# A change to a kernel

A Trainium2 kernel in raw Bass. Each change is traced through the code before it is run; then its result is given, and at the end why.

## The inputs

From the reference program:

~~~python
D_MODEL = 1024
BATCH = 1
SEQ = 256
DEPTH = 2
HEAD_DIM = 64
ROPE_THETA = 10000.0
RET_HEADS = 4
RET_DK = 64
RET_DV = 64
RET_CHUNK = 128
SWA_Q_HEADS = 6
SWA_KV_HEADS = 2
SWA_WINDOW = 128
SWA_BLOCK = 128
MLA_HEADS = 6
MLA_Q_RANK = 384
MLA_KV_RANK = 256
MLA_NOPE = 64
MLA_ROPE = 32
MLA_V = 64
MLA_BLOCK = 128
RET_W = RET_HEADS * RET_DV
SWA_W = SWA_Q_HEADS * HEAD_DIM
MLA_W = MLA_HEADS * MLA_V
D_MIX = RET_W + SWA_W + MLA_W
IN_SIZES = (
    RET_HEADS * RET_DK,
    RET_HEADS * RET_DK,
    RET_W,
    RET_W,
    SWA_Q_HEADS * HEAD_DIM,
    SWA_KV_HEADS * HEAD_DIM,
    SWA_KV_HEADS * HEAD_DIM,
    MLA_Q_RANK,
    MLA_KV_RANK,
    MLA_ROPE,
)
IN_COLS = sum(IN_SIZES)
N_EXPERTS = 16
N_GROUPS = 4
EXPERTS_PER_GROUP = N_EXPERTS // N_GROUPS
TOP_K = 2
D_EXPERT = 256
DEEPNORM_ALPHA = (2 * DEPTH) ** 0.25
DEEPNORM_BETA = (8 * DEPTH) ** -0.25
LN_EPS = 1e-5
RMS_EPS = 1e-6
NEG_INF = -1e30
N_HEADS = 8
N_KV_HEADS = 2
GQA_GROUP = N_HEADS // N_KV_HEADS
def setup_inputs(seed=0):
    out = dict(first_inputs(seed))
    for name, value in second_inputs(seed + 1).items():
        if name != "x":
            out[name + "_2"] = value
    return out
def setup_inputs(seed=0):
    import zlib
    import numpy as np
    out = dict(_drawn_inputs(seed))
    spreads = {}
    factors = {'ret_gn_w': 8.0,
     'swa_sinks': 8.0,
     'mla_q_norm_w': 5.607,
     'mla_kv_norm_w': 5.541,
     'b_gate_2': 8.0,
     'attn_sink_2': 23.925}
    for name, (base, spread) in spreads.items():
        noise = np.random.default_rng([zlib.crc32(name.encode()), seed]).standard_normal(out[name].shape)
        drawn = base * np.exp(spread * noise) if base else spread * noise
        out[name] = __import__('jax').numpy.asarray(drawn.astype(out[name].dtype))
    for name, factor in factors.items():
        out[name] = (out[name] * factor).astype(out[name].dtype)
    return out
~~~

## The kernel

This version passes the check below. Parts that the changes do not touch are left out, as marked.

~~~python
import numpy as np
import concourse.bass as bass
from concourse import mybir
from contextlib import ExitStack
F32 = mybir.dt.float32
F32R = mybir.dt.float32r
I32 = mybir.dt.int32
ACT = mybir.ActivationFunctionType
ALU = mybir.AluOpType
AX = mybir.AxisListType
P = 128
T = 256
NC = T // P
D = 1024
DK = D // P
DEPTH = 2
# ... lines 17 to 27 left out
NE, FE = 16, 256
# ... lines 29 to 34 left out
RING = 3
# ... lines 36 to 38 left out
S1_UQ, S1_UKV, S1_RQ, S1_OUT = 6, 8, 10, 14
S1 = S1_OUT + 4
# ... lines 41 to 63 left out
def _constants():
# ... lines 65 to 99 left out
    for w in POOLS:
        lo, hi = np.clip(t - w // 2, 0, T), np.clip(t + w // 2, 0, T)
# ... lines 102 to 117 left out
def job_table(jobs):
    at, count, release = {}, {}, []
    for n, (name, signal) in enumerate(jobs):
        at.setdefault(name, n)
        count[signal] = count.get(signal, 0) + 1
        release.append((signal, count[signal]))
    return at, release
AT1, RELEASE1 = job_table(JOBS1)
# ... lines 126 to 131 stand in the diff
    def after(self, l, n):
        return l * self.per_layer + (n + self.first)
def program(nc, a, out):
    ctx = ExitStack()
    with ctx:
        def sb(name, shape, dt=F32):
            return ctx.enter_context(nc.sbuf_tensor("sb_" + name, shape, dt))
        def signal(name, per_layer=0, first=0):
            return Signal(ctx.enter_context(nc.semaphore(name)), per_layer, first)
# ... lines 141 to 147 left out
        lat_hi = sb("lat_hi", [P, 5, T], F32R)
        lat_lo = sb("lat_lo", [P, 5, T], F32R)
        act_hi, act_lo = lat_hi[:, 0:2, :], lat_lo[:, 0:2, :]
        last_hi, last_lo = lat_hi[:, 2:4, :], lat_lo[:, 2:4, :]
        zero = sb("zero", [1, 512], F32R)
# ... lines 153 to 160 stand in the diff
        sinks2 = sb("sinks2", [P, DEPTH, AH])
        nsink = sb("nsink", [P, 2 * AH])
        rbias = sb("rbias", [P, 16])
        poolw = sb("poolw", [P, 4, P])
        half = sb("half", [P, 16])
        rw = sb("rw", [P, DK * NE + 16])
# ... lines 167 to 171 left out
        with ExitStack() as turn:
            proj = turn.enter_context(nc.sbuf_tensor("sb_proj", [P, NC, IN2], F32))
            arena = turn.enter_context(nc.sbuf_tensor("sb_arena", [P, 11584], F32))
        unit_work = sb("unit_work", [P, 2 * NC * FE])
# ... lines 176 to 182 stand in the diff
        pair_y = [tuple((y[:, p % 2, :] if p < PAIRS - 2 else late[p % 2]) for y, late in ((y_hi, xs_out[0]), (y_lo, xs_out[1])))
                  for p in range(PAIRS)]
        xg = sb("xg", [P, 2, DK, 8 * CAP])
        of_slot = [lat_hi[:, p, :] if p < 5 else lat_lo[:, p - 5, :] for p in range(PAIRS)]
        xg_flat = xg[:, :, :, :].rearrange("p h k n -> p (h k n)")
        moe = [None] * MOE_RING + [xg[:, 1, 4 * i:4 * i + 4, :].rearrange("p k n -> p (k n)") for i in range(MOE_FIRST)]
        for slots, own in ((RAW_SLOT, slabs[0:3]), (WHI_SLOT, slabs[3:6]), (WLO_SLOT, slabs[6:9])):
# ... lines 190 to 195 stand in the diff
        ident = c("ident")
        def carve(start):
# ... lines 198 to 222 left out
        normed = proj[:, :, GB:GB + D]
        by_k = lambda t: t.rearrange("p (k q) -> p k q", k=DK)
# ... lines 225 to 250 left out
        lrstd = take(2)
        scores = take(32).rearrange("p (c e) -> p c e", c=NC)
        biased = take(32).rearrange("p (c e) -> p c e", c=NC)
        order = take(32).rearrange("p (g n) -> p g n", g=8)
        gscore, ghot = take(8), take(8)
        hot = take(32).rearrange("p (c e) -> p c e", c=NC)
# ... lines 257 to 262 left out
        bank = [ctx.enter_context(nc.psum_tensor(f"bank{i}", [P, 512], F32)) for i in range(8)]
        TPB = 4
# ... lines 265 to 267 left out
        def ybank(ch, n):
            return bank[2 * ch + n]
# ... lines 270 to 273 left out
        x_in = [signal(f"x_in{ch}") for ch in range(NC)]
        ident_in, block_in, block2_in = signal("ident_in"), signal("block_in"), signal("block2_in")
        cols_in, small_in, zero_set, set_up = signal("cols_in"), signal("small_in"), signal("zero_set"), signal("set_up")
# ... lines 277 to 282 stand in the diff
        moe_in = [signal(f"moe_in{i}", 16 * moe_uses(i)) for i in range(MOE_RING + MOE_FIRST)]
        F = {}
        for name, n, first in (
            ("x_ready", 4, 2), ("cols", 1, 0), ("cur", 1, 0), ("opT", 8, 0), ("op_hi", 4, 0), ("op_lo", 4, 0),
            ("blk_c0", 5, 0), ("proj", 10, 0), ("ss_raw", 4, 0), ("ssq", 1, 0), ("rstd", 1, 0), ("latT", 3, 0),
            ("lat_hi", 3, 0), ("lat_lo", 3, 0), ("mla_q", 4, 0), ("mla_kv", 8, 0),
            ("sk2", 1, 0), ("mla_rot", 1, 0), ("ret_rot", 1, 0),
            ("job", len(JOBS1), 0), ("copied", 23, 0), ("masked", 12, 0), ("weighted", 4, 0),
# ... lines 291 to 298 stand in the diff
            ("y_hi", 2 * PAIRS, 0), ("y_lo", 2 * PAIRS, 0), ("y", 4, 0), ("turned", 4, 0), ("xT2", 4, 0),
        ):
            F[name] = signal("f_" + name, n, first)
# ... lines 302 to 315 left out
        def slab_number(base, per_layer, l, j):
            return l * per_layer + (j + base)
        def halves(buffers, first, second):
            return [[t[:, o:o + n] for t in buffers] for o, n in ((0, first), (HALF, second))]
        def split_hi(act, raw_count, number, slot, first=HALF, second=HALF, parts=(0, 1)):
            for i, (r, h) in enumerate(halves((raw[slot], whi[slot]), first, second)):
                if i not in parts:
                    continue
                if i == 0:
                    act.wait_ge(slab_done.sem, number + 1)
# ... lines 326 to 337 left out
        def moe_done(engine, l, s, layers_ago=0):
            done = F["done_b" if s % 2 else "done_a"]
# ... lines 340 to 351 left out
        def _(sp):
# ... lines 353 to 400 left out
                    sp.dma_start(table[:, i, :], a[name][bass.ds(l, 1), :].to_broadcast([P, D])).then_inc(F["table"].sem, 16)
# ... lines 402 to 430 left out
                expert_slab(MOE_FIRST + XT_SLOT, lambda: sp.wait_ge(F["logit"].sem, F["logit"].after(l, 8)))
                for i, name in enumerate(("ln2_g", "ln2_b")):
                    sp.wait_ge(F["ln1"].sem, F["ln1"].after(l, 4))
                    sp.dma_start(table[:, i, :], a[name][bass.ds(l, 1), :].to_broadcast([P, D])).then_inc(F["table"].sem, 16)
# ... lines 435 to 460 left out
            for l in range(DEPTH):
# ... lines 462 to 480 left out
                if l == DEPTH - 1:
                    sp.wait_ge(G["gate_in"].sem, G["gate_in"].after(l, 8))
                    sp.dma_start(table[:, 0, :], a["final_norm_2"].rearrange("(o n) -> o n", o=1).to_broadcast([P, D])).then_inc(block2_in.sem, 16)
                ffn(l, S2_FFN2, a["ffn2_w1_2"], a["ffn2_w3_2"], a["ffn2_w2_2"])
            for ch in range(NC):
                for nh, done in enumerate((final_a, final_d) if ch == 0 else (final_d, final_a)):
                    sp.wait_ge(done.sem, ch + 1)
                    cols_of = slice(512 * nh, 512 * nh + 512)
                    sp.dma_start(out[0, ch * P:ch * P + P, cols_of], normed[:, ch, cols_of]).then_inc(stored.sem, 16)
            sp.wait_ge(stored.sem, 64)
        @block.gpsimd
        def _(pool):
            nc.gpsimd.memset(half[:], -0.5)
            nc.gpsimd.memset(zero[:].bitcast(F32), 0.0).then_inc(zero_set.sem, 1)
            pool.sem_inc(lo_made.sem, 2 * RING)
            pool.sem_inc(slab_done.sem, RING)
            pool.sem_inc(F["done_a"].sem, MOE // 2)
            pool.sem_inc(F["done_b"].sem, MOE // 2)
            nc.gpsimd.memset(rw[:, DK * NE:], 0.0)
            small_loads = (
# ... lines 501 to 503 left out
                (rbias[:], a["router_bias"].rearrange("(o n) -> o n", o=1).to_broadcast([P, 16])),
                (rw[:, 0:DK * NE].rearrange("p (k n) -> p k n", k=DK), a["router_w"].rearrange("(k p) n -> p k n", p=P)),
            )
            for ch in range(NC):
# ... lines 508 to 514 stand in the diff
                pool.dma_start(dst, src).then_inc(small_in.sem, 16)
            pool.wait_ge(small_in.sem, 16 * len(small_loads))
            pool.sem_inc(set_up.sem, 1)
            pool.wait_ge(lo_made.sem, 2 * S1_UQ + 2 * RING)
            pool.dma_start(per_block[:], a["constants"][:, COMMON:COMMON + PER_BLOCK]).then_inc(block_in.sem, 16)
            def rotate(x1, x2, cos, sin, t1, t2):
                tt = nc.gpsimd.tensor_tensor
                tt(t1, x1, sin, ALU.mult)
                tt(t2, x2, sin, ALU.mult)
                pool.drain()
                tt(x1, x1, cos, ALU.mult)
                tt(x2, x2, cos, ALU.mult)
                pool.drain()
                tt(x1, x1, t2, ALU.subtract)
                tt(x2, x2, t1, ALU.add)
                pool.drain()
            def heads(view, h, d, tab, n):
                return view.rearrange("p (h d) -> p h d", d=d)
            for l in range(DEPTH):
                pool.wait_ge(F["ssq"].sem, F["ssq"].after(l, 1))
                nc.gpsimd.tensor_tensor(mla_rstd, ssq, half[:, 0:4], ALU.pow).then_inc(F["rstd"].sem, 1)
                pool.wait_ge(F["proj"].sem, F["proj"].after(l, 6))
# ... lines 537 to 540 left out
                pool.drain()
                pool.sem_inc(F["sk2"].sem, 1)
                pool.wait_ge(F["mla_q"].sem, F["mla_q"].after(l, 4))
                pool.wait_ge(F["mla_kv"].sem, F["mla_kv"].after(l, 8))
# ... lines 545 to 554 left out
                pool.drain()
                pool.sem_inc(F["mla_rot"].sem, 1)
                pool.wait_ge(F["proj"].sem, F["proj"].after(l, 8))
# ... lines 558 to 563 left out
                pool.sem_inc(F["ret_rot"].sem, 1)
                pool.wait_ge(F["ret_var"].sem, F["ret_var"].after(l, 1))
                nc.gpsimd.tensor_tensor(gn[:, 16:24], gn[:, 8:16], half[:, 0:8], ALU.pow).then_inc(F["ret_rstd"].sem, 1)
# ... lines 567 to 572 stand in the diff
            for ch in range(NC):
                pool.wait_ge(F["x_ready"].sem, F["x_ready"].after(DEPTH, 2 * ch - 2))
                pool.sem_inc(G["x_ready"].sem, 1)
            def rms(l, stage):
                pool.wait_ge(G["ss"].sem, G["ss"].after(l, stage + 1))
# ... lines 578 to 580 left out
            pool.wait_ge(G["ss"].sem, G["ss"].after(0, 1))
            nc.gpsimd.tensor_tensor(rms2[:, 1:2], ss2[:, 1:2], half[:, 0:1], ALU.pow).then_inc(G["rstd"].sem, 1)
            for l in range(DEPTH):
# ... lines 584 to 586 left out
                pool.wait_ge(G["proj"].sem, G["proj"].after(l, 4))
# ... lines 588 to 596 left out
                pool.drain()
                pool.sem_inc(G["rot"].sem, 1)
# ... lines 599 to 603 left out
        def _(pe):
            pe.wait_ge(zero_set.sem, 1)
            pe.wait_ge(ident_in.sem, 16)
            def wait(S, name, l, n):
                pe.wait_ge(S[name].sem, S[name].after(l, n))
# ... lines 609 to 641 left out
                    i.then_inc(S["opT"].sem, 1)
            def kept_busy(times, n, src, b=TPB):
                for _ in range(times):
                    nc.tensor.matmul(bank[b][:, 0:n], ident, src, start=True, stop=True)
# ... lines 646 to 689 left out
            def open_residual(ch, halves_of=range(2)):
                for nh in halves_of:
                    nc.tensor.matmul(ybank(ch, nh)[:, :], c("alpha"), x[:, ch, 512 * nh:512 * nh + 512], start=True, stop=False)
# ... lines 693 to 712 left out
            class Jobs:
# ... lines 714 to 721 left out
                def done(self, i):
# ... lines 723 to 732 left out
            for l in range(DEPTH):
# ... lines 734 to 756 left out
                if l == 0:
                    kept_busy(5, P, ident)
                x_transposed(0)
                if l == 0:
                    block1(0, 0, x_ready((0, 2), (0, 2)), first_half=True)
# ... lines 762 to 769 stand in the diff
                    o = CQ + t * P
                    for ch in range(NC):
                        i = nc.tensor.transpose(bank[4 + t // 2][:, (t % 2) * T + ch * P:(t % 2) * T + ch * P + P], proj[:, ch, o:o + P], ident)
# ... lines 773 to 778 left out
                for h in range(2):
# ... lines 780 to 789 left out
                    i.then_inc(slab_done.sem, 1)
# ... lines 791 to 887 left out
                for tiles, ready in (((2, 3), 2), ((0, 1), 5)):
                    wait(F, "mix_lo", l, ready)
                    for ch in range(NC):
                        for t in tiles:
                            tok = slice(ch * P, ch * P + P)
# ... lines 893 to 933 stand in the diff
                def count(out, last):
                    nc.tensor.matmul(out, ones, hot[:, 0, :], start=True, stop=False)
                    return nc.tensor.matmul(out, last, hot[:, 1, :], start=False, stop=True)
# ... lines 937 to 943 stand in the diff
                    to = in_slot[:, ch, 8 * half:8 * half + 8, :].rearrange("p e n -> p (e n)")
# ... lines 945 to 959 stand in the diff
                        gather(0, k, gather_bank(k), 1).then_inc(F["gathered"].sem, 1)
                def expert_slabs(s):
                    for n in (s, s + 1):
                        slot, use = moe_place(n)
                        pe.wait_ge(moe_in[slot].sem, moe_in[slot].after(l, 16 * (use + 1)))
                    return [moe[moe_place(n)[0]] for n in (s, s + 1)]
                streams = (slice(0, CAP), slice(CAP, P))
                done = ("done_a", "done_b")
                def pair_up(p):
# ... lines 969 to 972 left out
                    for h in range(2):
                        w = expert_slabs(up_slab(p, h))
                        for k in range(4):
# ... lines 976 to 979 left out
                            for e, r in enumerate(streams):
# ... lines 981 to 983 left out
                                if k == 3:
                                    i.then_inc(F[done[e]].sem, 1)
# ... lines 986 to 1026 left out
                def scatter(p, ch, nh):
                    wait(F, "y_lo", l, 2 * p + nh + 1)
                    hi, lo = (y[:, 512 * nh:512 * nh + 512] for y in pair_y[p])
# ... lines 1030 to 1118 left out
            for l in range(DEPTH):
# ... lines 1120 to 1136 left out
                        i.then_inc(G["opT"].sem, 1)
# ... lines 1138 to 1232 left out
                        i.then_inc(G["opT"].sem, 1)
# ... lines 1234 to 1250 left out
                for i in range(4):
                    h, nh = i // 2, i % 2
                    hi, lo = ((lat_hi, lat_lo), (op_hi, op_lo))[h]
# ... lines 1254 to 1265 left out
        def _(act):
            def wait(S, name, l, n):
                act.wait_ge(S[name].sem, S[name].after(l, n))
# ... lines 1269 to 1273 left out
            def units_hi(S, l, base, per_layer, j0, count, n0, col, more=True, second=lambda: None):
# ... lines 1275 to 1279 left out
                def silu(u, last_slab, chunks=range(NC)):
                    for ch in chunks:
# ... lines 1282 to 1285 left out
                        nc.scalar.activation(sg[:, ch, :], bank[HB + ch][:, 0:FE], ACT.Silu,
                                             scale=1.0 if col is None else col(ch)).then_inc(S["sg"].sem, 1)
# ... lines 1288 to 1313 left out
            for l in range(DEPTH):
# ... lines 1315 to 1381 left out
                for h in range(2):
                    act.wait_ge(slab_done.sem, slab_number(0, S1, l, S1_UQ + h) + 1 + RING)
                    for ch in range(NC):
                        nc.scalar.activation(proj[:, ch, MQ + 288 * h:MQ + 288 * h + 288], bank[2 + 4 * h + ch][:, 0:288], ACT.Copy,
                                             scale=mla_rstd[:, ch:ch + 1]).then_inc(F["mla_q"].sem, 1)
# ... lines 1387 to 1404 left out
                for n, h in enumerate(MLA_ORDER):
                    wait(F, "job", l, AT1["T_mla"] + n + 1)
                    nc.scalar.activation(mla_t[0:MD, h:h + MH + 1:MH, :], bank[4 + (AT1["T_mla"] + n) % 4][0:MD, :].rearrange("p (n t) -> p n t", n=2),
                                         ACT.Copy).then_inc(F["copied"].sem, 1)
# ... lines 1409 to 1416 left out
                act.drain()
# ... lines 1418 to 1424 left out
                def routing_out(n):
                    wait(F, "opT", l, 4 + n + 1)
                    ch, h = n // 2, n % 2
                    nc.scalar.activation(xT[:, 4 * h:4 * h + 4, ch * P:ch * P + P], bank[4 + n][:, :].rearrange("p (k t) -> p k t", k=4),
                                         ACT.Copy).then_inc(F["xT_a"].sem, 1)
                def logit_out(ch):
                    wait(F, "logit", l, 4 * ch + 4)
# ... lines 1432 to 1446 stand in the diff
                    wait(F, "gathered", l, k + 1)
                    nc.scalar.activation(xg[:, 0, k, :], gather_bank(k)[:, :], ACT.Copy).then_inc(F["xg_a"].sem, 1)
# ... lines 1449 to 1455 left out
                def down_hi(p, nh):
# ... lines 1457 to 1462 left out
                    nc.scalar.activation(pair_y[p][0][:, 512 * nh:512 * nh + 512], bank[6 + nh][:, :], ACT.Copy).then_inc(F["y_hi"].sem, 1)
                with act.If(size > CAP):
                    for n in range(4):
                        wait(F, "turned", l, n + 1)
                        ch, h = n // 2, n % 2
                        nc.scalar.activation(xT2[:, 4 * h:4 * h + 4, ch * P:ch * P + P], bank[4 + n][:, :].rearrange("p (k t) -> p k t", k=4),
                                             ACT.Copy).then_inc(F["xT2"].sem, 1)
# ... lines 1470 to 1480 left out
                    act.sem_inc(F["xT2"].sem, 4)
# ... lines 1482 to 1496 left out
            for l in range(DEPTH):
# ... lines 1498 to 1503 left out
                def operand_hi_k(stage, banks=TPB):
                    for n in range(4):
                        wait(G, "opT", l, (0, 4, 12)[stage] + n + 1)
                        for k in range(2):
                            t = 2 * n + k
                            i = nc.scalar.activation(op_hi[:, t, :], bank[banks + n][:, k * T:k * T + T], ACT.Copy,
                                                     scale=cur2[:, 8 * stage + t:8 * stage + t + 1])
# ... lines 1511 to 1629 left out
        def _(dve):
            tt, ts, stt = nc.vector.tensor_tensor, nc.vector.tensor_scalar, nc.vector.scalar_tensor_tensor
            def wait(S, name, l, n):
                dve.wait_ge(S[name].sem, S[name].after(l, n))
# ... lines 1634 to 1637 left out
            def slab_is_done(number):
                dve.wait_ge(slab_done.sem, number + 1 + RING)
# ... lines 1640 to 1673 left out
            def scaled_lo(ch, halves_of=range(2)):
                for h in halves_of:
                    dve.wait_ge(part_hi.sem, 2 * ch + h + 1)
                    for k in range(4):
                        if k == 2:
                            dve.wait_ge(G["op_hi"].sem, G["op_hi"].after(0, 2 * ch + h + 1))
# ... lines 1680 to 1693 left out
            for l in range(DEPTH):
                if l == 0:
                    for h, (made, lo) in enumerate(((first_hi, first_lo), (hi_made, lo_made))):
                        dve.wait_ge(made.sem, 1)
                        tile_of = slice(512 * h, 512 * h + 512)
                        tt(wlo[0][:, tile_of], raw[0][:, tile_of], whi[0][:, tile_of].bitcast(F32), ALU.subtract).then_inc(lo.sem, 1)
                        operand_lo_c(F, l, h, TPB, ((0, h),))
                    lo1(0, 0, (1,))
                operand_lo_c(F, l, 2, TPB, ((1, 0), (1, 1)))
                for j in range(1 if l == 0 else 2, 6):
                    if j < RING:
# ... lines 1705 to 1711 stand in the diff
                    layer_columns(0, VECTORS2, cur2, 7 * DEPTH).then_inc(G["cur"].sem, 1)
                dve.wait_ge(set_up.sem, 1)
# ... lines 1714 to 1719 stand in the diff
                ts(ssq[:, 0:2], ss_raw1[:, 0:2], 1.0 / 384, RMS_EPS, ALU.mult, ALU.add)
                ts(ssq[:, 2:4], ss_raw1[:, 2:4], 1.0 / 256, RMS_EPS, ALU.mult, ALU.add).then_inc(F["ssq"].sem, 1)
                for n, tiles in enumerate(((0, 1), (2, 3), (4,))):
# ... lines 1723 to 1729 left out
                def mask(group, n, seg, scale, name):
                    wait(F, "job", l, n + 1)
                    m = c(name).unsqueeze(1).to_broadcast([P, 3, P])
                    stt(out=s1[:, group % 2, :, seg * P:seg * P + P], in0=bank[4 + n % 4][:, 0:384].rearrange("p (h n) -> p h n", h=3),
                        scalar=scale, in1=m, op0=ALU.mult, op1=ALU.add).then_inc(F["masked"].sem, 1)
                def maxima(group):
                    b = group % 2
                    dve.drain()
                    o = 8 * b
                    row_max(negm[:, o:o + 3], s1[:, b, :, 0:P])
                    nc.vector.tensor_reduce(negm[:, o + 3:o + 6], s1[:, b, :, P:3 * P], axis=AX.X, op=ALU.max, negate=True) \
                        if group < 2 else \
                        nc.vector.tensor_reduce(negm[:, o + 3:o + 6], s1[:, b, :, P:3 * P], axis=AX.X, op=ALU.max, negate=True).then_inc(F["negm"].sem, 1)
                    if group < 2:
                        dve.drain()
# ... lines 1745 to 1791 left out
                for h in range(RH):
                    n = AT1["s_ret"] + h
                    wait(F, "job", l, n + 1)
                    tt(ret_w[:, h, :], bank[4 + n % 4][:, 0:384], decay[:, h, :], ALU.mult).then_inc(F["weighted"].sem, 1)
# ... lines 1796 to 1803 left out
                dve.drain()
                ts(gn[:, 0:8], gn[:, 0:8], 1.0 / HD, None, ALU.mult)
                dve.drain()
                tt(heads(rot1), o, by_head(0), ALU.subtract).then_inc(F["ret_out"].sem, 1)
                dve.drain()
                tt(rot2, rot1, rot1, ALU.mult)
                dve.drain()
                nc.vector.tensor_reduce(gn[:, 8:16], heads(rot2), axis=AX.X, op=ALU.add)
                dve.drain()
                ts(gn[:, 8:16], gn[:, 8:16], 1.0 / HD, LN_EPS, ALU.mult, ALU.add).then_inc(F["ret_var"].sem, 1)
                wait(F, "silu_g", l, 1)
                tt(ret_c, ret_c, proj[:, :, RG:RG + 256], ALU.mult)
                dve.drain()
                wait(F, "ret_rstd", l, 1)
                tt(heads(rot1), heads(rot1), by_head(16), ALU.mult).then_inc(F["ro"].sem, 1)
                mix_lo(2, AT1["o_mla"], 5, 2)
                mix_lo(3, AT1["o_mla"] + 1, 7, 1)
                mix_lo(4, AT1["T_ro"], 0, 2, True)
# ... lines 1822 to 1828 stand in the diff
                            there(ch, nh)
                            nc.vector.bn_stats(stats[:, ch, 6 * nh:6 * nh + 6], ybank(ch, nh)[:, :])
                            if ch and between is not None:
                                between(nh)
                        dve.drain()
                        nc.vector.bn_aggr(mv[:, ch, :], stats[:, ch, :])
                        dve.drain()
                        ts(lve[:, ch:ch + 1], mv[:, ch, 1:2], LN_EPS, None, ALU.add).then_inc(F["ln_var"].sem, 1)
                        for nh in range(2):
                            cols_of = slice(512 * nh, 512 * nh + 512)
                            stt(out=x[:, ch, cols_of], in0=ybank(ch, nh)[:, :], scalar=mv[:, ch, 0:1], in1=table[:, 0, cols_of],
# ... lines 1840 to 1864 stand in the diff
                def ranks(v, groups, diff, beats, out):
                    n = [P, groups, 4, 4]
                    least = c("beat4").rearrange("p (i j) -> p i j", i=4).unsqueeze(1).to_broadcast(n)
                    step(tt(diff, v.unsqueeze(2).to_broadcast(n), v.unsqueeze(3).to_broadcast(n), ALU.subtract))
# ... lines 1869 to 1875 left out
                step(nc.vector.tensor_reduce(gscore, off_diagonal, axis=AX.XY, op=ALU.max))
                by_chunk = lambda t: t.rearrange("p (c g) -> p c g", c=NC)
                ranks(by_chunk(gscore), NC, above[:, 0:NC, :, :], beats[:, 0:NC, :, :], order[:, 0:NC, :])
                step(ts(by_chunk(ghot), order[:, 0:NC, :], 1.0, None, ALU.is_lt))
# ... lines 1880 to 1885 stand in the diff
                nc.vector.tensor_reduce(overflow[:], bank[5][:, 0:NE], axis=AX.X, op=ALU.max).then_inc(F["sized"].sem, 1)
                dve.drain()
                def slots(half, ch):
                    n = [P, 8, CAP]
                    tt(in_slot[:, ch, 8 * half:8 * half + 8, :], c("slot").unsqueeze(1).to_broadcast(n),
                       slot_of[:, ch, 8 * half:8 * half + 8].unsqueeze(2).to_broadcast(n), ALU.is_equal).then_inc(F["in_slot"].sem, 1)
# ... lines 1892 to 1904 left out
                dve.drain()
# ... lines 1906 to 1910 left out
                dve.drain()
# ... lines 1912 to 1918 left out
                def down_lo(p, nh):
                    wait(F, "y_hi", l, 2 * p + nh + 1)
                    hi, lo = (y[:, 512 * nh:512 * nh + 512] for y in pair_y[p])
# ... lines 1922 to 2146 left out
            def scaled(ch, nh):
                cols_of = slice(512 * nh, 512 * nh + 512)
                tt(normed[:, ch, cols_of], x[:, ch, cols_of], table[:, 0, cols_of], ALU.mult).then_inc(final_scaled.sem, 1)
# ... lines 2150 to 2188 left out
~~~

## The check

Each version is built for the chip and then run in the instruction-level simulator with its race detector on. The run must end, and the outputs must be finite and agree with the reference within bounds. A version can fail by a data race, a semaphore race, a deadlock, NaN or inf, wrong values, a read of memory that it has not written, or a refusal by the build. The simulator fills memory that was never written with NaN and refuses most reads of bytes that still belong to an earlier tile. The race detector takes semaphore waits and drains, with what follows from them, as order. Queue order serves between TensorE's matmuls and transposes, except in the row-tile case below; on another engine it does not order a compute instruction's write after an earlier compute instruction's read, whatever the distance. It also counts as data races, when nothing orders them, two engines on one PSUM bank and 32-partition quadrant, reads included; two matmuls from different row tiles of one tiling mode into one bank and quadrant; and two Pool instructions in which different Q7 cores both read or both write the same 16 partitions, the cores being counted from each operand's start partition. A wait on an engine's compute instruction covers its earlier compute instructions. Most reads of SBUF or PSUM bytes last written under another tensor's name are refused, padding included.

## Change 1, to the kernel above

~~~diff
--- before.py
+++ after.py
@@ -126,6 +126,8 @@
 AT2, RELEASE2 = job_table(JOBS2)
 VECTORS1 = (("mla_q_norm_w", 3), ("mla_kv_norm_w", 2), ("ret_gn_w", 2))
 VECTORS2 = (("ffn1_norm_2", 8), ("mix_norm_2", 8), ("ffn2_norm_2", 8), ("pool_scale_2", 4))
+NORM1 = (("ln1_g", DK), ("ln1_b", DK))
+COLS = 35 * DEPTH
 class Signal:
     def __init__(self, sem, per_layer, first=0):
         self.sem, self.per_layer, self.first = sem, per_layer, first
@@ -153,8 +155,8 @@
         const = sb("const", [P, COMMON])
         per_block = sb("per_block", [P, PER_BLOCK])
         table = sb("table", [P, 2, D])
-        rows_of = sb("rows_of", [35 * DEPTH, P])
-        cols = sb("cols", [P, 35 * DEPTH])
+        rows_of = sb("rows_of", [COLS + 2 * DK * DEPTH, P])
+        cols = sb("cols", [P, COLS])
         cur1 = sb("cur1", [P, 7])
         cur2 = sb("cur2", [P, 28])
         sinks = sb("sinks", [P, DEPTH, SWH])
@@ -176,7 +178,7 @@
         xT = sb("xT", [P, DK, T])
         with ExitStack() as taken:
             xs_hi, xs_lo = (taken.enter_context(nc.sbuf_tensor("sb_" + name, [P, NC, DK, P], F32R)) for name in ("xs_hi", "xs_lo"))
-        xT2, _ = sb("xT2", [P, DK, T]), sb("under_xs_lo", [P, DK, T])
+        xT2, sums_of = sb("xT2", [P, DK, T]), sb("sums_of", [P, NC, D])
         in_slot = sb("in_slot", [P, NC, NE, CAP], F32R)
         y_hi, y_lo = (t[:, :, :].rearrange("p (b k) t -> p b (k t)", b=2) for t in (op_hi, op_lo))
         xs_out = [[t[:, b, :, :].rearrange("p k q -> p (k q)") for b in range(2)] for t in (xs_hi, xs_lo)]
@@ -190,6 +192,12 @@
             for i, t in zip(slots, own):
                 moe[i] = t
         moe[BLOCK_SLOT], moe[XT_SLOT] = per_block, xT[:, :, :].rearrange("p k t -> p (k t)")
+        rw_tiles = rw[:, 0:DK * NE].rearrange("p (k n) -> p k n", k=DK)
+        by_layer = poolw[:].rearrange("p a b -> p (a b)")
+        rw_of = [by_layer[:, DK * NE * l:DK * NE * l + DK * NE + NE] for l in range(DEPTH)]
+        rw_g = [t[:, 0:DK * NE].rearrange("p (k n) -> p k n", k=DK) for t in rw_of]
+        rw_b = [by_layer[:, DK * NE * DEPTH:DK * NE * (DEPTH + 1)].rearrange("p (k n) -> p k n", k=DK), rw_tiles]
+        tails, rw_sums = by_layer[:, 384:384 + DEPTH * NE], by_layer[:, 416:416 + 2 * DEPTH * NE]
         def c(name):
             o, n = CONST[name]
             return const[:, o:o + n]
@@ -277,6 +285,7 @@
         stored = signal("stored")
         raw_in = [[signal(f"raw_in{i}_{half}") for half in range(2)] for i in range(RING)]
         hi_made, lo_made, slab_done = signal("hi_made"), signal("lo_made"), signal("slab_done")
+        rw_summed, rw_total, rw_centred = signal("rw_summed"), signal("rw_total"), signal("rw_centred")
         first_hi, first_lo = signal("first_hi"), signal("first_lo")
         part_hi, part_lo = signal("part_hi"), signal("part_lo")
         first_ss, first_rstd = signal("first_ss"), signal("first_rstd")
@@ -291,8 +300,8 @@
             ("mix_hi", 5, 0), ("mix_lo", 5, 0), ("ret_out", 1, 0), ("negm", 4, 0), ("exped", 4, 0),
             ("probs", 4, 0), ("silu_g", 1, 0), ("ret_var", 1, 0), ("ret_rstd", 1, 0), ("ro", 1, 0),
             ("mix_c0", 2, 0), ("ln_var", 4, 0), ("ln_rstd", 4, 0), ("ln1", 4, 0), ("table", 64, 0),
-            ("xT_a", 3, 0), ("xT_d", 1, 0), ("logit", 8, 0), ("logit_out", 2, 0), ("folded", 2, 0), ("routed", 1, 0),
-            ("hot", 1, 0), ("counted", 1, 0), ("ranked", 1, 0), ("sized", 1, 0), ("in_slot", 4, 0), ("xs_hi", 2, 0), ("xs_lo", 4, 0),
+            ("sums_out", 4, 0), ("xT_a", 4, 0), ("logit", 8, 0), ("logit_out", 2, 0), ("folded", 2, 0), ("scaled", 1, 0), ("normed", 2, 0), ("logits", 1, 0), ("routed", 1, 0),
+            ("hot", 1, 0), ("counted", 1, 0), ("ranked", 1, 0), ("sized", 1, 0), ("in_slot", 4, 0), ("xs_hi", 2, 0), ("xs_lo0", 1, 0), ("xs_lo", 3, 0),
             ("gathered", 2 * DK, 0), ("xg_a", 4, 0), ("xg_d", 12, 0), ("gates", 1, 0), ("slot", PAIRS, 0), ("of_slot", PAIRS, 0),
             ("sg", PAIRS, 0), ("a", PAIRS, 0), ("aT", PAIRS, 0), ("aT_out", PAIRS, 0),
             ("done_a", MOE // 2, MOE // 2), ("done_b", MOE // 2, MOE // 2), ("y0_a", PAIRS, 0), ("y0_b", PAIRS, 0),
@@ -508,7 +517,7 @@
                 pool.wait_ge(x_in[ch].sem, 16)
                 pool.sem_inc(F["x_ready"].sem, 1)
             r = 0
-            for name, n in VECTORS1 + VECTORS2:
+            for name, n in VECTORS1 + VECTORS2 + NORM1:
                 pool.dma_start(rows_of[r:r + DEPTH * n, :], a[name].rearrange("l (k p) -> (l k) p", p=P)).then_inc(cols_in.sem, 16)
                 r += DEPTH * n
             for dst, src in small_loads:
@@ -567,6 +576,15 @@
                 for n in range(4):
                     pool.wait_ge(F["ln_var"].sem, F["ln_var"].after(l, n + 1))
                     nc.gpsimd.tensor_tensor(lrstd[:, n % 2:n % 2 + 1], lve[:, n % 2:n % 2 + 1], half[:, 0:1], ALU.pow).then_inc(F["ln_rstd"].sem, 1)
+                    if n == 1:
+                        for nh in range(2):
+                            v, cols_of = x[:, 1, 512 * nh:512 * nh + 512], slice(512 * nh, 512 * nh + 512)
+                            pool.wait_ge(F["normed"].sem, F["normed"].after(l, nh + 1))
+                            nc.gpsimd.tensor_tensor(v, v, table[:, 1, cols_of], ALU.add).then_inc(F["ln1"].sem, 1)
+                        pool.wait_ge(F["xs_hi"].sem, F["xs_hi"].after(l, 1))
+                        lo, hi = (t[:, 0, 4:8, :] for t in (xs_lo, xs_hi))
+                        v = x[:, 0, 512:1024].rearrange("p (q j) -> p j q", j=4)
+                        nc.gpsimd.tensor_tensor(lo, v, hi.bitcast(F32), ALU.subtract).then_inc(F["xs_lo0"].sem, 1)
                 moe_done(pool, l, last_use(BLOCK_SLOT))
                 block = slice(COMMON, COMMON + PER_BLOCK) if l < DEPTH - 1 else slice(COMMON + PER_BLOCK, COMMON + 2 * PER_BLOCK)
                 pool.dma_start(per_block[:], a["constants"][:, block]).then_inc(block_in.sem, 16)
@@ -762,8 +780,8 @@
                 else:
                     slabs_by_chunk(num(0), 0, lambda ch: bank[ch][:, :], F["blk_c0"], x_ready((0, DK - 2), (0, DK - 1)), False)
                 block1(1, 2)
-                pe.wait_ge(cols_in.sem, 16 * (len(VECTORS1) + len(VECTORS2)))
-                n = 35 * DEPTH
+                pe.wait_ge(cols_in.sem, 16 * (len(VECTORS1) + len(VECTORS2) + len(NORM1)))
+                n = COLS + 2 * DK * DEPTH
                 nc.tensor.transpose(bank[7][:, 0:n], rows_of[:, :], ident[0:n, 0:n]).then_inc(F["cols"].sem, 1)
                 wait(F, "proj", l, 4)
                 for t in range(5):
@@ -893,41 +911,49 @@
                             i = products(ybank(ch, 0)[:, :], op_hi[:, t, tok], op_lo[:, t, tok], *tile(S1_OUT % RING, 512, 2, t, 0, 512), False, False)
                 i.then_inc(slab_done.sem, 1)
                 slab(num(S1_OUT + 1), (S1_OUT + 1) % RING, 512, range(4), lambda ch: ybank(ch, 1)[:, :], False, False)
+                if l == 0:
+                    pe.wait_ge(rw_summed.sem, 1)
+                    nc.tensor.matmul(bank[4][:, 0:2 * DEPTH * NE], c("ones"), rw_sums, start=True, stop=True).then_inc(rw_total.sem, 1)
+                def routing_transposes(ch, halves_of=range(2)):
+                    for h in halves_of:
+                        wait(F, "sums_out", l, 2 * ch + h + 1)
+                        for k in range(4):
+                            i = nc.tensor.transpose(bank[4 + 2 * ch + h][:, k * P:k * P + P], by_k(sums_of[:, ch, :])[:, 4 * h + k, :], ident)
+                        i.then_inc(F["opT"].sem, 1)
                 for ch in range(NC):
                     for nh in range(2):
                         if ch == 0:
                             slab_ready(num(S1_OUT + 2 + nh))
+                        elif nh == 1:
+                            if l == 0:
+                                pe.wait_ge(rw_centred.sem, 1)
+                            routing_transposes(0)
                         for k in range(4):
                             tok = slice(ch * P, ch * P + P)
                             i = products(ybank(ch, nh)[:, :], op_hi[:, 4 + k, tok], op_lo[:, 4 + k, tok],
                                          *tile((S1_OUT + 2 + nh) % RING, 512, 2, k, 0, 512), False, k == 3)
                         i.then_inc(F["mix_c0"].sem if ch == 0 else slab_done.sem, 1)
-                def routing_transposes(ch):
-                    for h in range(2):
-                        wait(F, "ln1", l, 2 * ch + h + 1)
-                        for k in range(4):
-                            i = nc.tensor.transpose(bank[4 + 2 * ch + h][:, k * P:k * P + P], by_k(x[:, ch, :])[:, 4 * h + k, :], ident)
-                        i.then_inc(F["opT"].sem, 1)
                 def router(ch):
                     for k in range(DK):
                         if k % 4 == 0:
-                            wait(F, *((("xT_a", l, 1), ("xT_a", l, 2)), (("xT_a", l, 3), ("xT_d", l, 1)))[ch][k // 4])
+                            wait(F, "xT_a", l, 2 * ch + k // 4 + 1)
                         r = slice(32 * (k % 4), 32 * (k % 4) + 32)
-                        i = nc.tensor.matmul(bank[4 + 2 * ch][r, 0:P], rw[:, NE * k:NE * k + 32], xT[:, k, ch * P:ch * P + P], start=k < 4, stop=k >= 4)
+                        i = nc.tensor.matmul(bank[4 + 2 * ch][r, 0:P], rw_of[l][:, NE * k:NE * k + 32], xT[:, k, ch * P:ch * P + P], start=k < 4, stop=k >= 4)
                         if k >= 4:
                             i.then_inc(F["logit"].sem, 1)
                 def fold(ch):
                     wait(F, "logit_out", l, ch + 1)
                     nc.tensor.matmul(bank[5][:, NE * ch:NE * ch + NE], logits_t[:, ch, :], c("fold"), start=True, stop=True).then_inc(F["folded"].sem, 1)
-                routing_transposes(0)
+                routing_transposes(1)
                 router(0)
+                router(1)
+                fold(0)
+                fold(1)
+                wait(F, "ln1", l, 2)
                 open_residual(0)
-                routing_transposes(1)
-                fold(0)
-                router(1)
-                fold(1)
-                open_residual(1)
-                kept_busy(3, 512, const[:, 0:512])
+                wait(F, "ln1", l, 3)
+                open_residual(1, (0,))
+                kept_busy(1, 512, const[:, 0:512])
                 wait(F, "hot", l, 1)
                 b = bank[4]
                 before, ones = c("before"), c("ones")
@@ -937,7 +963,8 @@
                 nc.tensor.matmul(b[:, 0:NE], before, hot[:, 0, :], start=True, stop=True)
                 count(b[:, NE:2 * NE], before).then_inc(F["ranked"].sem, 1)
                 count(bank[5][:, 0:NE], ones).then_inc(F["counted"].sem, 1)
-                kept_busy(1, 512, const[:, 0:512], 7)
+                wait(F, "ln1", l, 4)
+                open_residual(1, (1,))
                 wait(F, "sized", l, 1)
                 size = pe.value_load(overflow[0:1, 0:1], min_val=0, max_val=T)
                 def gather(half, k, b, ch):
@@ -945,15 +972,16 @@
                     nc.tensor.matmul(b[:, :], xs_hi[:, ch, k, :], to, start=ch == 0, stop=False)
                     return nc.tensor.matmul(b[:, :], xs_lo[:, ch, k, :], to, start=False, stop=ch == 1)
                 def early_gather():
-                    wait(F, "xs_lo", l, 2)
+                    wait(F, "xs_lo0", l, 1)
+                    wait(F, "xs_lo", l, 1)
                     wait(F, "in_slot", l, 1)
                     for k in range(4):
                         gather(0, k, gather_bank(k), 0)
-                    wait(F, "xs_lo", l, 3)
+                    wait(F, "xs_lo", l, 2)
                     wait(F, "in_slot", l, 2)
                     for k in range(4):
                         gather(0, k, gather_bank(k), 1).then_inc(F["gathered"].sem, 1)
-                    wait(F, "xs_lo", l, 4)
+                    wait(F, "xs_lo", l, 3)
                     for k, (name, n) in zip(range(4, DK), (("xg_a", 1), ("xg_d", 1), ("xg_a", 2), ("xg_a", 3))):
                         wait(F, name, l, n)
                         gather(0, k, gather_bank(k), 0)
@@ -1432,15 +1460,34 @@
                     nc.scalar.activation(logits_t[:, ch, :], bank[4 + 2 * ch][:, 0:P], ACT.Copy).then_inc(F["logit_out"].sem, 1)
                 def token_hi(ch):
                     nc.scalar.activation(tiles_of(xs_hi[:, ch, :, :]), by_slab(x[:, ch, :]), ACT.Copy).then_inc(F["xs_hi"].sem, 1)
+                def sums_out(ch, nh):
+                    if ch == 0:
+                        wait(F, "mix_c0", l, nh + 1)
+                    else:
+                        act.wait_ge(slab_done.sem, slab_number(0, S1, l, S1_OUT + 2 + nh) + 1 + RING)
+                    nc.scalar.activation(sums_of[:, ch, 512 * nh:512 * nh + 512], ybank(ch, nh)[:, :], ACT.Copy).then_inc(F["sums_out"].sem, 1)
                 nc.scalar.preload_act_table(ACT.Sigmoid)
+                sums_out(0, 0)
+                sums_out(0, 1)
+                sums_out(1, 0)
                 routing_out(0)
                 routing_out(1)
+                sums_out(1, 1)
+                routing_out(2)
+                routing_out(3)
                 logit_out(0)
+                logit_out(1)
+                def scaled(nh):
+                    v = x[:, 1, 512 * nh:512 * nh + 512]
+                    nc.scalar.activation(v, v, ACT.Copy, scale=lrstd[:, 1:2]).then_inc(F["normed"].sem, 1)
+                wait(F, "scaled", l, 1)
+                scaled(0)
+                wait(F, "logits", l, 1)
+                nc.scalar.activation(scores, biased, ACT.Sigmoid).then_inc(F["routed"].sem, 1)
+                scaled(1)
+                wait(F, "ln1", l, 2)
                 token_hi(0)
-                routing_out(2)
-                logit_out(1)
-                wait(F, "folded", l, 2)
-                nc.scalar.activation(scores.rearrange("p c e -> p (c e)"), bank[5][:, 0:32], ACT.Sigmoid).then_inc(F["routed"].sem, 1)
+                wait(F, "ln1", l, 4)
                 token_hi(1)
                 nc.scalar.preload_act_table(ACT.Silu)
                 for k in range(0, DK, 2):
@@ -1705,7 +1752,7 @@
                         moe_done(dve, l, last_use(WLO_SLOT[j]), 1)
                     lo1(l, j)
                 wait(F, "cols", l, 1)
-                nc.vector.tensor_copy(cols[:], bank[7][:, 0:35 * DEPTH])
+                nc.vector.tensor_copy(cols[:], bank[7][:, 0:COLS])
                 dve.drain()
                 layer_columns(l, VECTORS1, cur1, 0)
                 if l == DEPTH - 1:
@@ -1714,6 +1761,14 @@
                 if l == 0:
                     for n in range(3):
                         nc.vector.tensor_copy(pick[:, n * P:n * P + P], ident)
+                    for i, weighed in enumerate((rw_g, rw_b)):
+                        for n in range(DEPTH):
+                            o = COLS + DK * (DEPTH * i + n)
+                            tt(weighed[n], rw_tiles, bank[7][:, o:o + DK].unsqueeze(2).to_broadcast([P, DK, NE]), ALU.mult)
+                    dve.drain()
+                    for n, t in enumerate((*rw_g, *rw_b)):
+                        i = nc.vector.tensor_reduce(rw_sums[:, NE * n:NE * n + NE], t.rearrange("p k e -> p e k"), axis=AX.X, op=ALU.add)
+                    i.then_inc(rw_summed.sem, 1)
                 ts(nsink[:, 0:12].rearrange("p (c h) -> p c h", c=NC), sinks[:, bass.ds(l, 1), :].to_broadcast([P, NC, SWH]),
                    -1.0, None, ALU.mult).then_inc(F["cur"].sem, 1)
                 wait(F, "ss_raw", l, 4)
@@ -1822,7 +1877,7 @@
                 lo1(l, 15)
                 lo1(l, 16)
                 lo1(l, 17)
-                def layer_norm(n0, there, done, between=None):
+                def layer_norm(n0, there, done, between=None, last=None):
                     wait(F, "table", l, 16 * (n0 + 2))
                     for ch in range(NC):
                         for nh in range(2):
@@ -1840,25 +1895,32 @@
                                 op0=ALU.subtract, op1=ALU.mult)
                         dve.drain()
                         wait(F, "ln_rstd", l, n0 + ch + 1)
+                        if ch and last is not None:
+                            last()
+                            break
                         for nh in range(2):
                             v, cols_of = x[:, ch, 512 * nh:512 * nh + 512], slice(512 * nh, 512 * nh + 512)
                             stt(out=v, in0=v, scalar=lrstd[:, ch:ch + 1], in1=table[:, 1, cols_of],
                                 op0=ALU.mult, op1=ALU.add).then_inc(F[done].sem, 1)
-                def mixed(ch, nh):
-                    if ch == 0:
-                        wait(F, "mix_c0", l, nh + 1)
-                    else:
-                        slab_is_done(slab_number(0, S1, l, S1_OUT + 2 + nh))
-                layer_norm(0, mixed, "ln1")
+                if l == 0:
+                    dve.wait_ge(rw_total.sem, 1)
+                    for n in range(DEPTH):
+                        stt(out=rw_g[n], in0=bank[4][:, NE * n:NE * n + NE].unsqueeze(1).to_broadcast([P, DK, NE]), scalar=-1.0 / D, in1=rw_g[n],
+                            op0=ALU.mult, op1=ALU.add)
+                    nc.vector.tensor_copy(tails, bank[4][:, DEPTH * NE:2 * DEPTH * NE]).then_inc(rw_centred.sem, 1)
+                def logits():
+                    dve.sem_inc(F["scaled"].sem, 1)
+                    wait(F, "folded", l, 2)
+                    for ch in range(NC):
+                        i = stt(out=biased[:, ch, :], in0=bank[5][:, NE * ch:NE * ch + NE], scalar=lrstd[:, ch:ch + 1],
+                                in1=tails[:, NE * l:NE * l + NE], op0=ALU.mult, op1=ALU.add)
+                    i.then_inc(F["logits"].sem, 1)
+                layer_norm(0, lambda ch, nh: wait(F, "sums_out", l, 2 * ch + nh + 1), "ln1", last=logits)
                 def token_lo(ch, h):
                     wait(F, "xs_hi", l, ch + 1)
                     lo, hi = (t[:, ch, 4 * h:4 * h + 4, :] for t in (xs_lo, xs_hi))
                     v = x[:, ch, 512 * h:512 * h + 512].rearrange("p (q j) -> p j q", j=4)
                     tt(lo, v, hi.bitcast(F32), ALU.subtract).then_inc(F["xs_lo"].sem, 1)
-                wait(F, "opT", l, 8)
-                nc.vector.tensor_copy(xT[:, 4:8, P:T], bank[7][:, :].rearrange("p (k t) -> p k t", k=4)).then_inc(F["xT_d"].sem, 1)
-                token_lo(0, 0)
-                token_lo(0, 1)
                 wait(F, "routed", l, 1)
                 def step(i):
                     dve.drain()
@@ -1880,6 +1942,7 @@
                 ranks(grouped, 8, above, beats, order)
                 stt(out=hot.rearrange("p c (g n) -> p (c g) n", g=4), in0=order, scalar=2.0, in1=ghot.unsqueeze(2).to_broadcast([P, 8, 4]),
                     op0=ALU.is_lt, op1=ALU.mult).then_inc(F["hot"].sem, 1)
+                token_lo(0, 0)
                 wait(F, "ranked", l, 1)
                 stt(out=slot_of, in0=bank[4][:, 0:2 * NE].rearrange("p (c e) -> p c e", c=NC), scalar=1.0, in1=hot, op0=ALU.add, op1=ALU.mult)
                 wait(F, "counted", l, 1)
~~~

### Trace

1. Hunks in order.
 - `NORM1` and `COLS = 70` are new.
 - `rows_of` grows to 102 rows; `cols` keeps 70 columns.
 - `under_xs_lo` becomes `sums_of`, [P, 2, 1024].
 - Views of `poolw` (512 columns) appear: `rw_of`, `rw_g`, `rw_b`, `tails`, `rw_sums`. `rw_b[1]` is `rw_tiles`, a view of `rw`.
 - Three set-up semaphores are added; the F counts change (`sums_out` 4, `xT_a` 4, `xs_lo0` 1, `xs_lo` 3, and others).
 - Pool loads two more vectors, and adds `table[:, 1]` and one low part.
 - PE transposes 102 rows into bank 7, sums router weights into bank 4, transposes `sums_of`, and reorders router, folds and residuals.
 - ACT copies `ybank` to `sums_of`, scales half of `x`, and takes the sigmoid of `biased`.
 - DVE multiplies router weights by norm vectors, reduces, centres, and forms `biased`; `layer_norm` gains `last`.

2. Do the rows and counts agree? 2*7 + 2*28 = 70 rows, then 2*16 = 32, giving 102. The DMA count is 3 + 4 + 2 = 9, so PE waits for 144. The column `o = COLS + DK * (DEPTH * i + n)` gives 70, 78, 86 and 94, ending at 102. The transpose output of 102 fp32 columns fits one bank. This closes.

3. Are the views of `poolw` disjoint? `rw_g[0]` is 0:128, `rw_g[1]` is 128:256, `rw_b[0]` is 256:384, `tails` is 384:416 and `rw_sums` is 416:480. `rw_of[0]` is 0:144 and reaches into `rw_g[1]`; `rw_of[1]` is 128:272 and reaches into `rw_b[0]`. At k = 7 the stationary operand takes columns 112:144, so the extra sixteen are finite weights rather than the old zeros. For k < 7 the extra columns already held the next tile, so these rows carried unrelated products before; the `fold` constant itself is left out. The load of `poolw` for the second block is also left out, so its order cannot be settled here.

4. Is bank 7 still intact when the new multiplications read it? They stand after `wait(F, "cols", l, 1)` on DVE. PE next writes banks 4 to 6 with the latent transposes, and bank 7 as `bank[2 + 4 * h + ch]` at h = 1, ch = 1. That product's operands include the low latents, which DVE appears to make in the loop after `F["ssq"]`, later in its queue; the PE wait itself is left out. No contrary line is printed. Each multiplication has one PSUM input, which the Trainium skill's PSUM page allows.

5. Now the multiplication loop by hand, at l = 0:
 `tt(weighed[n], rw_tiles, bank[7][:, o:o + DK]..., ALU.mult)`.
 - Trip i=0, n=0: reads `rw[:, 0:128]`, writes `poolw` 0:128.
 - Trip i=0, n=1: reads `rw[:, 0:128]`, writes 128:256.
 - Trip i=1, n=0: reads `rw[:, 0:128]`, writes 256:384.
 - Trip i=1, n=1: `weighed[n]` is `rw_b[1]`, which is `rw_tiles`; it reads and writes `rw[:, 0:128]`.

 Does anything stand between the third trip's read and the fourth trip's write? The loop contains only `o = ...` and `tt`. There is no `dve.drain()` and no wait; the first drain comes after the loop. `dve.wait_ge(set_up.sem, 1)` stands before it and orders only the Pool loads. By the check, queue order on an engine other than TensorE does not order a write after an earlier read, whatever the distance. Three DVE reads of `rw` are therefore unordered with a DVE write to the same bytes.

6. Could the fourth trip be ordered in some other way? Its own in-place read is within one instruction and is not the issue. No semaphore is incremented by the first three trips. The Trainium skill's page on VectorE warns that the flush after each operation does not serve as a data fence, so it cannot stand in for a drain here. Elsewhere, for example in `rotate`, reads of `x1` are followed by a drain before `x1` is overwritten. The suspicion stands: a data race on `rw`, on the first layer, on every schedule.

7. Is the later part of set-up sound? After the drain the reductions write `rw_sums`, and the last increments `rw_summed`; PE waits for it and writes bank 4. DVE waits for `rw_total`, rewrites `rw_g` (its reduction reads lie many drains back), and increments `rw_centred` on the copy to `tails`. PE waits for `rw_centred` before `routing_transposes(0)` writes bank 4. This part is ordered.

8. Do ACT and DVE meet in `ybank`? DVE's `bn_stats` waits for `sums_out` number 2*ch + nh + 1, so ACT has finished that bank. `open_residual(0)` waits for `ln1` at 2, after DVE's reads of banks 0 and 1. Halves of chunk 1 wait for 3 and 4. Those counts come through Pool, which waits for ACT's `normed`, and ACT waits for `scaled`, incremented after DVE's drain. Bank reuse is covered.

9. Can different increments meet a wait on `ln1`? DVE gives the first two, and Pool's third follows `scaled`, which follows the DVE drain. The order 1, 2, 3, 4 is fixed. `xs_lo0` has Pool as its sole producer. `xs_lo` is waited for up to 3, and one `token_lo(0, 0)` is printed, the others being left out.

10. Do `sums_of` and `xs_lo` clash? They share bytes. Within a layer PE's transposes end before `routing_out` copies, and the low parts are written only after `xs_hi` or `routed`, which follow from those. The router writes bank 4 only after `xT_a` 1 and bank 6 after `xT_a` 3, so ACT's reads of both are over. `fold` into bank 5 comes after `logit_out`, hence after `routing_out(1)`.

11. Weighing: the race of step 5 is certain and arises early in layer 0, before any changed router result is used. In hardware the in-order stream would probably give correct values, but the detector counts the pair. Left-out lines about `poolw` are a smaller and later risk. The forecast is a failure by a data race on `rw[:, 0:128]` between the DVE reads of the first three multiplications and the write of the fourth.

Verdict before the run: it fails with a data race (chance of passing: 8 in 100).

### Result

The version passed the check. It also gave the right result on a Trainium2 chip.

## Why change 1 passed

A near version was refused by the build:

~~~text
ValueError: I-1010: Engine Pool is invalid for TensorScalarPtr instruction. Must be DVE. A scalar_tensor_tensor runs only on the Vector engine (DVE), and the compiler refuses the program. Use nc.vector.scalar_tensor_tensor
  line 2243, in kernel: program(nc, aps, out)
  line 500, in program: @block.gpsimd
  line 584, in _: nc.gpsimd.scalar_tensor_tensor(out=v, in0=v, scalar=lrstd[:, 1:2], in1=table[:, 1, cols_of],
~~~

From that version to this one (the hunks that bear on the fault; 4 others are left out):

~~~diff
--- before.py
+++ after.py
@@ -301,6 +301,6 @@
             ("probs", 4, 0), ("silu_g", 1, 0), ("ret_var", 1, 0), ("ret_rstd", 1, 0), ("ro", 1, 0),
             ("mix_c0", 2, 0), ("ln_var", 4, 0), ("ln_rstd", 4, 0), ("ln1", 4, 0), ("table", 64, 0),
-            ("sums_out", 4, 0), ("xT_a", 4, 0), ("logit", 8, 0), ("logit_out", 2, 0), ("folded", 2, 0), ("scaled", 1, 0), ("logits", 1, 0), ("routed", 1, 0),
-            ("hot", 1, 0), ("counted", 1, 0), ("ranked", 1, 0), ("sized", 1, 0), ("in_slot", 4, 0), ("xs_hi", 2, 0), ("xs_lo", 4, 0),
+            ("sums_out", 4, 0), ("xT_a", 4, 0), ("logit", 8, 0), ("logit_out", 2, 0), ("folded", 2, 0), ("scaled", 1, 0), ("normed", 2, 0), ("logits", 1, 0), ("routed", 1, 0),
+            ("hot", 1, 0), ("counted", 1, 0), ("ranked", 1, 0), ("sized", 1, 0), ("in_slot", 4, 0), ("xs_hi", 2, 0), ("xs_lo0", 1, 0), ("xs_lo", 3, 0),
             ("gathered", 2 * DK, 0), ("xg_a", 4, 0), ("xg_d", 12, 0), ("gates", 1, 0), ("slot", PAIRS, 0), ("of_slot", PAIRS, 0),
             ("sg", PAIRS, 0), ("a", PAIRS, 0), ("aT", PAIRS, 0), ("aT_out", PAIRS, 0),
@@ -578,15 +578,12 @@
                     nc.gpsimd.tensor_tensor(lrstd[:, n % 2:n % 2 + 1], lve[:, n % 2:n % 2 + 1], half[:, 0:1], ALU.pow).then_inc(F["ln_rstd"].sem, 1)
                     if n == 1:
-                        pool.drain()
-                        pool.wait_ge(F["scaled"].sem, F["scaled"].after(l, 1))
                         for nh in range(2):
                             v, cols_of = x[:, 1, 512 * nh:512 * nh + 512], slice(512 * nh, 512 * nh + 512)
-                            nc.gpsimd.scalar_tensor_tensor(out=v, in0=v, scalar=lrstd[:, 1:2], in1=table[:, 1, cols_of],
-                                                           op0=ALU.mult, op1=ALU.add).then_inc(F["ln1"].sem, 1)
+                            pool.wait_ge(F["normed"].sem, F["normed"].after(l, nh + 1))
+                            nc.gpsimd.tensor_tensor(v, v, table[:, 1, cols_of], ALU.add).then_inc(F["ln1"].sem, 1)
                         pool.wait_ge(F["xs_hi"].sem, F["xs_hi"].after(l, 1))
-                        for h in range(2):
-                            lo, hi = (t[:, 0, 4 * h:4 * h + 4, :] for t in (xs_lo, xs_hi))
-                            v = x[:, 0, 512 * h:512 * h + 512].rearrange("p (q j) -> p j q", j=4)
-                            nc.gpsimd.tensor_tensor(lo, v, hi.bitcast(F32), ALU.subtract).then_inc(F["xs_lo"].sem, 1)
+                        lo, hi = (t[:, 0, 4:8, :] for t in (xs_lo, xs_hi))
+                        v = x[:, 0, 512:1024].rearrange("p (q j) -> p j q", j=4)
+                        nc.gpsimd.tensor_tensor(lo, v, hi.bitcast(F32), ALU.subtract).then_inc(F["xs_lo0"].sem, 1)
                 moe_done(pool, l, last_use(BLOCK_SLOT))
                 block = slice(COMMON, COMMON + PER_BLOCK) if l < DEPTH - 1 else slice(COMMON + PER_BLOCK, COMMON + 2 * PER_BLOCK)
@@ -1479,6 +1478,12 @@
                 logit_out(0)
                 logit_out(1)
+                def scaled(nh):
+                    v = x[:, 1, 512 * nh:512 * nh + 512]
+                    nc.scalar.activation(v, v, ACT.Copy, scale=lrstd[:, 1:2]).then_inc(F["normed"].sem, 1)
+                wait(F, "scaled", l, 1)
+                scaled(0)
                 wait(F, "logits", l, 1)
                 nc.scalar.activation(scores, biased, ACT.Sigmoid).then_inc(F["routed"].sem, 1)
+                scaled(1)
                 wait(F, "ln1", l, 2)
                 token_hi(0)
~~~

The near version stopped at the build: "A scalar_tensor_tensor runs only on the Vector engine (DVE)". Its Pool did multiply and add at once. This version splits that work: ACT's `scaled(nh)` multiplies by `lrstd[:, 1:2]`, and Pool's `tensor_tensor(v, v, table[:, 1, cols_of], ALU.add)` adds. The deciding engine rule comes from the message.

The split passes one half of `x` through three engines. DVE writes it, drains, waits for `ln_rstd`, and only then runs `dve.sem_inc(F["scaled"].sem, 1)`. ACT waits for `scaled`, which also covers Pool's write of `lrstd`. Pool waits for `normed` at nh + 1. PE then waits for `ln1` at 3 and 4 before opening chunk 1's residuals. DVE's two `ln1` increments precede `scaled`, so the count has one order.

The place that looked weakest is `tt(weighed[n], rw_tiles, ...)`, whose fourth trip overwrites `rw[:, 0:128]` with no drain after three reads. The simulator did not report it, and the chip gave the right result. Why the detector accepts it is not shown: the fourth trip itself reads those bytes on the same engine, and likely that later read stands for the earlier ones. No run isolates this.

The trace in hindsight. The forecast rested on step 5: "Three DVE reads of `rw` are therefore unordered with a DVE write to the same bytes." It followed the check's wording literally and assumed each earlier read would be reported. Step 6 set aside the fourth trip's own read as "not the issue", although `rw_b[1]` being `rw_tiles` makes that trip a reader before it is the writer, the one printed feature that sets this pair apart. That this decides it is likely, not shown. Step 6 also leaned on the VectorE page's DRAIN warning, which measures read-after-write; it says nothing that makes a later write overtake an earlier read. Step 11's "certain" was therefore too strong.

Steps 8 and 9 did close the handover through `scaled`, `normed` and `ln1`, but no step asked whether Pool may run its new instruction. The plain `tensor_tensor` with `ALU.add` on SBUF operands used here is legal there, as `rotate` already shows.

To carry over. When part of a fused DVE operation moves to Pool, check that Pool accepts the instruction, then follow each semaphore of the split. Where an in-place instruction ends a run of same-engine reads of its bytes, treat a race report as possible rather than certain.
